# A change to a kernel

A Trainium2 kernel in raw Bass. Each change is traced through the code before it is run; then its result is given, and at the end why.

## The inputs

From the reference program:

~~~python
D_MODEL = 1024
BATCH = 1
SEQ = 256
DEPTH = 2
N_MIXERS = 3
GRID_W = 64
Q_BLOCK = 128
EPS = 1e-6
D_FF = 2816
FFN_RES = 0.5
DIFF_HEAD_DIM = 64
DIFF_HEADS = D_MODEL // (2 * DIFF_HEAD_DIM)
ROPE_THETA = 500000.0
ROPE_DIMS = DIFF_HEAD_DIM // 4
NA_HEAD_DIM = 64
NA_HEADS = D_MODEL // NA_HEAD_DIM
NA_WIN_H = 8
NA_WIN_W = 16
GQA_HEAD_DIM = 64
GQA_Q_HEADS = D_MODEL // GQA_HEAD_DIM
GQA_KV_HEADS = GQA_Q_HEADS // 4
AXIAL_THETA = 10000.0
N_A = len(range(0, DEPTH, N_MIXERS))
N_B = len(range(1, DEPTH, N_MIXERS))
N_C = len(range(2, DEPTH, N_MIXERS))
DEPTH_2 = 1
HEAD_DIM = 64
N_MOBA_HEADS = 8
N_FOX_HEADS = 8
MOBA_WIDTH = N_MOBA_HEADS * HEAD_DIM
FOX_WIDTH = N_FOX_HEADS * HEAD_DIM
MOBA_BLOCK = 256
MOBA_TOPK = 3
Q_CHUNK = 128
ROPE_DIM = HEAD_DIM // 4
D_FF_2 = 11 * D_MODEL // 4
CONV_WIDTH = 3
NORM_EPS = 1e-6
N_BRANCH = 2
NEG_INF = -1e30
IN_SPLITS = (MOBA_WIDTH, MOBA_WIDTH, MOBA_WIDTH, FOX_WIDTH, FOX_WIDTH, FOX_WIDTH, N_FOX_HEADS, N_BRANCH * D_MODEL)
def setup_inputs(seed=0):
    out = dict(first_inputs(seed))
    for name, value in second_inputs(seed + 1).items():
        if name != "x":
            out[name + "_2"] = value
    return out
def setup_inputs(seed=0):
    import zlib
    import numpy as np
    out = dict(_drawn_inputs(seed))
    spreads = {}
    factors = {'attn_norm_g_2': 8.0,
     'b_forget_2': 8.0,
     'b_gate_2': 5.538,
     'moba_q_norm_g_2': 8.0,
     'moba_k_norm_g_2': 8.0,
     'fox_q_norm_g_2': 8.0,
     'fox_k_norm_g_2': 8.0,
     'ffn_norm_g_2': 6.829,
     'ffn_conv_b_2': 8.0}
    for name, (base, spread) in spreads.items():
        noise = np.random.default_rng([zlib.crc32(name.encode()), seed]).standard_normal(out[name].shape)
        drawn = base * np.exp(spread * noise) if base else spread * noise
        out[name] = __import__('jax').numpy.asarray(drawn.astype(out[name].dtype))
    for name, factor in factors.items():
        out[name] = (out[name] * factor).astype(out[name].dtype)
    return out
~~~

## The kernel

This version passes the check below. Parts that the changes do not touch are left out, as marked.

~~~python
from contextlib import ExitStack
import concourse.bass as bass
from concourse import mybir
F32 = mybir.dt.float32
F32R = mybir.dt.float32r
ALU = mybir.AluOpType
ACT = mybir.ActivationFunctionType
AX_X = mybir.AxisListType.X
P = 128
S = 256
NT = S // P
D = 1024
KT = D // P
# ... lines 14 to 17 left out
RING = 6
DMA2 = 32
UP = KT // 2
# ... lines 21 to 23 left out
GW = 64
GR = S // GW
NAH = 16
# ... lines 27 to 32 stand in the diff
          diff_lambda, diff_subln, na_w_in, na_w_out, na_rpb, attn_norm_g_2, w_in_2, b_forget_2,
          b_gate_2, moba_q_norm_g_2, moba_k_norm_g_2, fox_q_norm_g_2, fox_k_norm_g_2,
# ... lines 35 to 37 left out
    with ctx:
        def sb(name, shape, dt=F32):
            return ctx.enter_context(nc.sbuf_tensor(name, shape, dt))
        def sem(name):
            return ctx.enter_context(nc.semaphore(name))
        raw = sb("raw", [P, RING, 2, 512])
        whi = sb("whi", [P, RING, 2, 512], F32R)
        wlo = sb("wlo", [P, RING, 2, 512], F32R)
        h = sb("h", [P, NT, D])
        xhi = sb("xhi", [P, KT, S], F32R)
        xlo = sb("xlo", [P, KT, S], F32R)
# ... lines 49 to 61 left out
        rowsA = sqa[0:96, 0:P]
        rowsB = sqa[0:B_END, P:2 * P]
        o_sb = qkv[:, :, 0:D]
        gA = sb("gA", [P, 96])
        gB = sb("gB", [P, B_END])
# ... lines 67 to 93 left out
        ident = cst[:, C_ID:C_ID + P]
# ... lines 95 to 111 left out
        ps = ctx.enter_context(nc.psum_tensor("ps", [P, 8, 512], F32))
        Y, Z = 0, 4
        scratch = nc.dram_tensor("rpb_scratch", (240, 127), F32, kind="Internal").ap()
        s_dma = [sem(f"unit_landed{i}") for i in range(RING)]
        s_hi = sem("hi_done")
        s_lo = sem("lo_done")
        s_used = sem("unit_used")
        s_cst = sem("ident_landed")
        s_cst2 = sem("consts_landed")
# ... lines 121 to 127 stand in the diff
        s_gev = sem("gains_ready")
        s_gp = sem("post_gain_landed")
        s_src = sem("xt_source_ready")
        s_tr = sem("xt_transposed")
        s_xh = sem("xt_hi")
        s_xl = sem("xt_lo")
# ... lines 134 to 196 left out
        def bank(b, t=0, w=2):
# ... lines 198 to 200 left out
        def slot(n0):
            return n0 % RING
        def load(sp, n0, it, dsts_srcs):
            s = slot(n0)
            sp.wait_ge(s_lo, n0 + 1 + RING * it)
            for dst, src in dsts_srcs(raw[:, s]):
                sp.dma_start(dst, src).then_inc(s_dma[s], 16)
        def hi(act, n0, it=0):
            if isinstance(it, int) and n0 + RING * it >= N_UNITS:
                return
            s = slot(n0)
            act.wait_ge(s_dma[s], DMA2 * (n0 // RING + 1) + DMA2 * it)
            act.wait_ge(s_used, n0 + 1 + RING * it)
            nc.scalar.copy(whi[:, s], raw[:, s]).then_inc(s_hi, 1)
        def lo(dve, n0, it=0):
            if isinstance(it, int) and n0 + RING * it >= N_UNITS:
                return
            s = slot(n0)
            dve.wait_ge(s_hi, n0 + 1 + RING * it)
            nc.vector.tensor_tensor(wlo[:, s], raw[:, s], whi[:, s].bitcast(F32), ALU.subtract).then_inc(s_lo, 1)
        def mm3(outs, ahi, alo, s, i, start, stop):
            last = None
            for t in range(NT):
                c = slice(t * P, (t + 1) * P)
                nc.tensor.matmul(outs[t], ahi[:, c], whi[:, s, i], start=start, stop=False)
                nc.tensor.matmul(outs[t], ahi[:, c], wlo[:, s, i], start=False, stop=False)
# ... lines 227 to 251 stand in the diff
            last.then_inc(s_used, 1)
        def row_unit(pe, n0, it, ahi, alo, base, start, stop, between=None):
            s = slot(n0)
            pe.wait_ge(s_lo, RING + n0 + 1 + RING * it)
            for i in range(2):
                last = mm3([ps[:, base + i], ps[:, base + 2 + i]], ahi, alo, s, i, start, stop)
                if i == 0 and between is not None:
                    between()
            last.then_inc(s_used, 1)
        def last_rows(pe, n0, acts, base, ready=None):
            for u in range(2):
                pe.wait_ge(s_lo, RING + n0 + u + 1)
            for idx, u in ((0, 0), (1, 0), (0, 1), (1, 1), (2, 0), (2, 1), (3, 0), (3, 1)):
# ... lines 265 to 272 left out
                last = nc.tensor.matmul(o, alo[:, c], whi[:, w, i], start=False, stop=u == 1)
                if idx == 3:
                    last.then_inc(s_used, 1)
                elif u == 1:
                    last.then_inc(s_yt, 1)
        def y_bank(eng, yt, last, idx):
            if idx < 3:
                eng.wait_ge(s_yt, 3 * (yt - 1) + idx + 1)
            else:
                eng.wait_ge(s_used, used(last))
        def keep_warm(pe, count, out_):
            for _ in range(count):
                nc.tensor.matmul(out_, ident, ident, start=True, stop=True)
        def xt_pe(pe, r, src, reverse=False, base=Z):
# ... lines 287 to 306 stand in the diff
                if gain is None:
                    ins = nc.scalar.copy(xhi[:, 2 * b:2 * b + 2, :].rearrange("p k c -> p (k c)"), ps[:, base + b])
                else:
                    for i in range(2):
                        ins = nc.scalar.activation(xhi[:, 2 * b + i], ps[:, base + b, i * S:(i + 1) * S], ACT.Copy,
                                                   scale=gain(2 * b + i))
                ins.then_inc(s_xh, 1)
                if b == 1 and late is not None:
# ... lines 315 to 321 stand in the diff
                                                  ALU.subtract)
                else:
                    for i in range(2):
                        ins = nc.vector.scalar_tensor_tensor(
                            out=xlo[:, 2 * b + i], in0=ps[:, base + b, i * S:(i + 1) * S], scalar=gain(2 * b + i),
                            in1=xhi[:, 2 * b + i].bitcast(F32), op0=ALU.mult, op1=ALU.subtract)
                ins.then_inc(s_xl, 1)
                if b in (1, 3) and late is not None:
                    lo(dve, late - (b == 1))
        def gainA(layer, j):
            return lambda k: gA[:, (layer * 6 + j) * KT + k:(layer * 6 + j) * KT + k + 1]
        def gainB(c0):
            return lambda k: gB[:, c0 + k:c0 + k + 1]
# ... lines 335 to 340 left out
        class Steps:
            def __init__(self, eng, s):
                self.eng, self.s, self.n = eng, s, 0
            def done(self, ins):
                ins.then_inc(self.s, 1)
                self.n += 1
                self.eng.wait_ge(self.s, self.n)
        def rstd(steps, out_, ss, n, factor=1.0):
            g = 1.0 / (factor * factor)
            w = out_.shape[-1]
            steps.done(nc.gpsimd.tensor_scalar(out_, ss, g / n, EPS * g, ALU.mult, ALU.add))
            return nc.gpsimd.tensor_tensor(out_, out_, nh[:, 0:w], ALU.pow)
# ... lines 353 to 367 stand in the diff
            pool.wait_ge(s_kz, 2 * m + 1)
            nc.gpsimd.memset(kT1[0:HD], 0.0).then_inc(s_kz, 1)
            pool.wait_ge(s_kz, 2 * m + 2)
        def post_pool(pool, steps, q, factor):
            for t in range(NT):
                pool.wait_ge(s_ssy, 4 * q + 2 * t + 2)
# ... lines 374 to 390 stand in the diff
                body(it)
            if not more:
                body(NCH - 2)
        def gu_unit(sp, n0, it, j, c, wg, wu):
            def parts(dst):
                return [(dst[:, :, 0:FC], wg.rearrange("(k p) f -> p k f", p=P)[:, 2 * j:2 * j + 2, bass.ds(c * FC, FC)]),
                        (dst[:, :, FC:2 * FC], wu.rearrange("(k p) f -> p k f", p=P)[:, 2 * j:2 * j + 2, bass.ds(c * FC, FC)])]
            load(sp, n0, it, parts)
        def down_unit(sp, n0, it, w, row):
# ... lines 400 to 408 stand in the diff
                for j in range(2):
                    down_unit(sp, n0 + 8 + j, it, wd, it * FC + j * P)
            if gain is not None:
# ... lines 412 to 423 stand in the diff
            def body(it, start):
                pe.wait_ge(s_htl, b + 2 * it + 2)
                if early and not start:
                    row_unit(pe, n0 + 8, it, thi[:, 0], tlo[:, 0], Y, start, False, lambda: turn(it + 1))
                else:
                    row_unit(pe, n0 + 8, it, thi[:, 0], tlo[:, 0], Y, start, False)
                    turn(it + 1)
                row_unit(pe, n0 + 9, it, thi[:, 1], tlo[:, 1], Y, False, False)
            body(0, True)
            with pe.Fori(1, NCH - 1) as it:
                gate_up(pe, n0 + 4, it)
                body(it, False)
            if early:
                keep_warm(pe, 6, ps[:, Z, 0:P])
            pe.wait_ge(s_htl, b + 2 * NCH - 1)
            last_rows(pe, n0 + 64, [(thi[:, j], tlo[:, j]) for j in range(2)], Y, (s_htl, b + 2 * NCH))
        def rows_used(eng, n0, c, j):
# ... lines 441 to 447 stand in the diff
                for j in range(2):
                    for t in range(NT):
# ... lines 450 to 456 stand in the diff
                act.wait_ge(s_used, used(last))
                for t in range(NT):
                    nc.scalar.activation(silu[:, t], ps[:, base + t, 0:FC], ACT.Silu, scale=rx[:, t:t + 1]).then_inc(s_si, 1)
            def hidden(c, j):
# ... lines 461 to 463 left out
                nc.scalar.copy(thi[:, j], ps[:, Z + 2 + j, 0:S]).then_inc(s_hth, 1)
# ... lines 465 to 471 stand in the diff
            def body(it):
                for j in range(3):
                    hi(act, n0 + RING + 4 + j, it)
# ... lines 475 to 480 left out
        def ffn_dve(dve, f, n0):
            b = NCH * f
            def gated(c, base=Z):
                for t in range(NT):
                    dve.wait_ge(s_si, 2 * b + 2 * c + t + 1)
                    nc.vector.scalar_tensor_tensor(out=hs[:, t], in0=ps[:, base + t, FC:2 * FC], scalar=rx[:, t:t + 1],
                                                   in1=silu[:, t], op0=ALU.mult, op1=ALU.mult).then_inc(s_hc, 1)
            def hidden(c, j):
                dve.wait_ge(s_hth, 2 * b + 2 * c + j + 1)
                nc.vector.tensor_tensor(tlo[:, j], ps[:, Z + 2 + j, 0:S], thi[:, j].bitcast(F32),
# ... lines 491 to 497 stand in the diff
            def body(it):
                for j in range(3):
                    lo(dve, n0 + RING + 4 + j, it)
# ... lines 501 to 511 left out
        def row_sp(sp, n0, w, rows):
# ... lines 513 to 525 stand in the diff
        def tops_dve(dve, n0, units=range(UP)):
            for j in units:
                lo(dve, n0 + RING + j)
        def evac_act(act, m, n0, e, r, order):
            act.wait_ge(s_used, used(n0 + UP * e + 3))
            if e == 0:
                act.wait_ge(s_rx, r + 1)
            nc.scalar.activation(qkv[:, 0, order[e] * 512:(order[e] + 1) * 512], ps[:, chunk_bank(e)], ACT.Copy,
                                 scale=rx[:, 0:1]).then_inc(s_qa, 1)
        def evac_dve(dve, m, n0, e, r, order):
            dve.wait_ge(s_used, used(n0 + UP * e + 3))
            if e == 0:
                dve.wait_ge(s_rx, r + 1)
            nc.vector.tensor_scalar(qkv[:, 1, order[e] * 512:(order[e] + 1) * 512], ps[:, chunk_bank(e) + 1],
                                    rx[:, 1:2], None, ALU.mult).then_inc(s_qv, 1)
        def proj_pe(pe, n0, r, kts, base, first=0, early=True):
            plain = kts - 2 if early else kts
            for j in range(plain):
                if first + j == 0:
# ... lines 545 to 554 stand in the diff
        TASKS = [(p, t) for t in range(NT) for p in range(8)]
        NTASK = len(TASKS)
        NEX = 3
# ... lines 558 to 564 left out
        def qk_turn(pe, m, kind, which):
            for bk in range(4):
                if which == 1:
                    pe.wait_ge(s_qta, 4 * m + bk + 1)
                for p in (2 * bk, 2 * bk + 1):
                    c0 = qk_cols(kind, p)[which]
                    for t in range(NT):
                        o = ps[:, Y + bk, (p % 2) * S + t * P:(p % 2) * S + (t + 1) * P]
                        a = qkv[:, t, c0:c0 + P]
                        if kind == "na" and which == 0:
                            ins = nc.tensor.matmul(o, a, flip, start=True, stop=True)
                        else:
                            ins = nc.tensor.transpose(o, a, ident)
                ins.then_inc(s_qt, 1)
# ... lines 579 to 593 left out
        def attn_pe(pe, m, kind, between):
# ... lines 595 to 605 left out
            def scores(i):
# ... lines 607 to 612 left out
                for c in range(2):
                    o = ps[:, Z + i % 2, c * S:c * S + w]
                    fox = kind == "b2" and p >= 4
                    ins = nc.tensor.matmul(o, qT[:, p, t * P:(t + 1) * P], (kT, kT1)[c][:, p, 0:w], start=True, stop=not fox)
# ... lines 617 to 698 left out
        def attn_dve(dve, steps, m, kind, between):
# ... lines 700 to 723 left out
            for i in range(NTASK + 1):
# ... lines 725 to 743 left out
                if i >= 1 and kind == "diff":
# ... lines 745 to 750 left out
                    nc.vector.scalar_tensor_tensor(out=ex[:, j % NEX, 0], in0=ex[:, j % NEX, 1], scalar=wgt[:, 1:2],
                                                   in1=ex[:, j % NEX, 0], op0=ALU.mult, op1=ALU.add).then_inc(s_a, 1)
# ... lines 753 to 764 left out
        def rope_dve(dve, steps, c0, groups):
            tmp = [qT[:, 0:4, :].rearrange("p k c -> p (k c)")[:, 0:groups * 16].rearrange("p (g c) -> p g c", c=16),
                   qT[:, 4:8, :].rearrange("p k c -> p (k c)")[:, 0:groups * 16].rearrange("p (g c) -> p g c", c=16)]
            for t in range(NT):
# ... lines 769 to 773 left out
                steps.done(nc.vector.tensor_tensor(tmp[1][:, :, 0:8], v[:, :, 8:16], nsin, ALU.mult))
                steps.done(nc.vector.tensor_tensor(tmp[1][:, :, 8:16], v[:, :, 0:8], psin, ALU.mult))
                last = nc.vector.tensor_tensor(v[:, :, 0:16], tmp[0], tmp[1], ALU.add)
# ... lines 777 to 787 stand in the diff
                pe.wait_ge(s_ug, 2 * c + 2)
                for g in range(2):
                    for j in range(2):
                        for t in range(NT):
                            ins = nc.tensor.transpose(ps[:, Z + 2 + g, j * S + t * P:j * S + (t + 1) * P],
                                                      ug[:, t, g * FC + j * P:g * FC + (j + 1) * P], ident)
                ins.then_inc(s_ut, 1)
            ffn_pe_with(pe, 4, n0, 11, turn, early=True)
        def conv_ffn_act(act):
            n0 = n["f4"]
            def copy_up(last, base=Z):
                act.wait_ge(s_used, used(last))
                for t in range(NT):
                    nc.scalar.activation(ug[:, t], ps[:, base + t], ACT.Copy, scale=rx[:, t:t + 1]).then_inc(s_ug, 1)
            def conv(c):
                act.wait_ge(s_ut, c + 1)
                act.wait_ge(s_cw, c + 1)
                for j in range(2):
                    nc.scalar.activation(cv0[:, j], ps[:, Z + 3, j * S:(j + 1) * S], ACT.Identity,
                                         scale=cw[:, 2, j:j + 1], bias=cw[:, 3, j:j + 1]).then_inc(s_c0, 1)
# ... lines 808 to 810 left out
            def hidden(c, j):
                act.wait_ge(s_cc, 2 * c + j + 1)
                rows_used(act, n0, c, j)
                nc.scalar.copy(thi[:, j], cv2[:, j]).then_inc(s_hth, 1)
# ... lines 815 to 821 stand in the diff
            hidden(0, 1)
# ... lines 823 to 832 left out
        def conv_ffn_dve(dve, steps):
            b, n0 = NCH * 4, n["f4"]
            taps = gB[:, B_CONV:B_END].rearrange("p (k f) -> p k f", k=TAPS + 1)
            def conv(c):
# ... lines 837 to 839 left out
                for j in range(2):
                    nc.vector.scalar_tensor_tensor(out=cv0[:, j, 1:S], in0=ps[:, Z + 3, j * S:(j + 1) * S - 1],
                                                   scalar=cw[:, 1, j:j + 1], in1=cv0[:, j, 1:S],
                                                   op0=ALU.mult, op1=ALU.add).then_inc(s_t1, 1)
# ... lines 844 to 875 left out
        ffn_w = [(ffn1_wg[0], ffn1_wu[0], ffn1_wd[0]), (ffn2_wg[0], ffn2_wu[0], ffn2_wd[0]),
# ... lines 877 to 880 left out
        def post_gain(sp, q):
            if q >= 1:
                sp.wait_ge(s_src, POST_SRC[q - 1])
            i, j = POST[q]
            sp.dma_start(gpost[:], norm_g[i, j:j + 1, :].broadcast_to([P, D])).then_inc(s_gp, 16)
# ... lines 886 to 895 stand in the diff
            ffn_sp(sp, n["f1"], *ffn_w[1], 2)
            ffn_sp(sp, n["f2"], *ffn_w[2], 3)
# ... lines 898 to 908 left out
            for idx in range(4):
                t, c = idx // 2, slice((idx % 2) * 512, (idx % 2 + 1) * 512)
                sp.wait_ge(s_src, FINAL_SRC - 3 + idx)
# ... lines 912 to 914 left out
        def _(pool):
            steps = Steps(pool, s_p)
            pool.dma_start(rowsB[B_ATTN:B_ATTN + 8], attn_norm_g_2.rearrange("a (k c) -> (a k) c", c=P)).then_inc(s_rowsB, 16)
            pool.dma_start(rowsB[B_FFN:B_FFN + 8], ffn_norm_g_2.rearrange("a (k c) -> (a k) c", c=P)).then_inc(s_rowsB, 16)
            pool.dma_start(rowsB[B_SUB:B_SUB + 1], diff_subln).then_inc(s_rowsB, 16)
# ... lines 920 to 931 left out
            for r in range(GR):
                t, half = r // 2, r % 2
                for kr in range(GR):
                    src = bass.AP(scratch.tensor, (7 - r + kr) * 127, [[1, GW], [15 * 127, NAH], [1, GW]])
# ... lines 936 to 955 left out
            for i in range(NAP):
                t, rows = i // (NAP // NT), NAH * GR * NT // NAP
                pool.wait_ge(s_used, used(n["f1"] + 3 * i))
# ... lines 959 to 968 left out
            pool.dma_start(bgate, b_gate_2.rearrange("a b c -> a (b c)").broadcast_to([P, 2 * D])).then_inc(s_aux2, 16)
# ... lines 970 to 979 left out
                rstd(steps, ro[:, t], sso[:, t], HD).then_inc(s_ro, 1)
# ... lines 981 to 1002 stand in the diff
                    evac_act(act, m, n0, e, r, IN_ORDER)
# ... lines 1004 to 1009 left out
                def between(i):
                    if i == 2:
                        evac_act(act, m, n0, 5, r, IN_ORDER)
# ... lines 1013 to 1019 stand in the diff
            attn_act(act, 0, "diff", qkv_act(0, n["qkv0"], 1))
            act.wait_ge(s_sub, 1)
# ... lines 1022 to 1049 stand in the diff
            for e in range(4):
                tops_act(act, n0 + UP * e)
# ... lines 1052 to 1064 left out
            nc.scalar.activation(lf[:, 1], lf[:, 1], ACT.Exp, scale=-1.0).then_inc(s_fe, 1)
# ... lines 1066 to 1069 left out
            nc.scalar.copy(cH, ps[:, Y, 0:S]).then_inc(s_fh, 1)
# ... lines 1071 to 1084 left out
            for j in range(7):
                hi(act, n["bra"] + RING + j)
# ... lines 1087 to 1093 stand in the diff
        def _(dve):
# ... lines 1095 to 1109 stand in the diff
                    evac_dve(dve, m, n0, e, r, IN_ORDER)
                if rotate:
# ... lines 1112 to 1119 left out
                def between(i):
                    if i == 2:
                        evac_dve(dve, m, n0, 5, r, IN_ORDER)
# ... lines 1123 to 1129 stand in the diff
            nc.vector.tensor_reduce(lam[:, 0:2], lamp[:], AX_X, ALU.add).then_inc(s_lsum, 1)
            dve.wait_ge(s_lexp, 1)
            steps.done(nc.vector.tensor_tensor(lam[:, 5:6], lam[:, 3:4], lam[:, 2:3], ALU.subtract))
            steps.done(nc.vector.tensor_scalar(lam[:, 4:5], lam[:, 5:6], -LAM_INIT, None, ALU.add))
            dve.wait_ge(s_gev, 2)
            nc.vector.tensor_scalar(gB[:, B_SUB:B_SUB + 1], gB[:, B_SUB:B_SUB + 1], 1.0 - LAM_INIT, None,
                                    ALU.mult).then_inc(s_sub, 1)
            attn_dve(dve, steps, 0, "diff", qkv_dve(0, n["qkv0"], 1, True))
# ... lines 1138 to 1166 stand in the diff
            nc.vector.tensor_tensor(wfx[:, :, 8:16], wf[:], wfx[:, :, 0:8].bitcast(F32), ALU.subtract).then_inc(s_wfl, 1)
            for e in range(4):
# ... lines 1169 to 1180 left out
            def gate_logits(c):
                dve.wait_ge(s_used, used(ng + UP * c + 3))
# ... lines 1183 to 1237 left out
            dve.wait_ge(s_used, used(n["bra"] + 3))
# ... lines 1239 to 1243 left out
            for idx in range(4):
                t, c = idx // 2, slice((idx % 2) * 512, (idx % 2 + 1) * 512)
                y_bank(dve, 7, n["brb"] + 3, idx)
                if idx >= 2:
                    dve.wait_ge(s_src, 36 + idx - 1)
                steps.done(nc.vector.tensor_tensor(sqa[:, c], gates[:, t, D + (idx % 2) * 512:D + (idx % 2 + 1) * 512], ps[:, Y + idx], ALU.mult))
                nc.vector.tensor_tensor(osb[:, t, c], osb[:, t, c], sqa[:, c], ALU.add).then_inc(s_src, 1)
# ... lines 1251 to 1273 stand in the diff
                pe.wait_ge(s_qa, 6 * m + 4)
                pe.wait_ge(s_qv, 6 * m + 4)
# ... lines 1276 to 1278 left out
                chunk_pe(pe, m, n0, 5, range(2, 3))
                def between(i):
# ... lines 1281 to 1299 stand in the diff
                if c < 2:
                    pe.wait_ge(s_qa, 17 + c)
                    pe.wait_ge(s_qv, 17 + c)
                else:
# ... lines 1304 to 1310 stand in the diff
                for k in range(KT):
# ... lines 1312 to 1319 stand in the diff
            forget_logits(1)
            chunk_pe(pe, 2, n0, 5, range(UP))
            gate_pe(0, range(UP))
            pe.wait_ge(s_fv, 3)
            for t in range(NT):
                ins = nc.tensor.matmul(ps[:, Y, 0:S], lf4[:, t], tri[:, t], start=t == 0, stop=t == NT - 1)
            ins.then_inc(s_fc, 1)
# ... lines 1327 to 1336 left out
                    gate_pe(3, range(3, UP))
# ... lines 1338 to 1348 stand in the diff
    c = np.zeros((P, C_END), np.float32)
# ... lines 1350 to 1393 left out
~~~

## The check

Each version is built for the chip and then run in the instruction-level simulator with its race detector on. The run must end, and the outputs must be finite and agree with the reference within bounds. A version can fail by a data race, a semaphore race, a deadlock, NaN or inf, wrong values, a read of memory that it has not written, or a refusal by the build. The simulator fills memory that was never written with NaN and refuses most reads of bytes that still belong to an earlier tile. The race detector takes semaphore waits and drains, with what follows from them, as order. Queue order serves between TensorE's matmuls and transposes, except in the row-tile case below; on another engine it does not order a compute instruction's write after an earlier compute instruction's read, whatever the distance. It also counts as data races, when nothing orders them, two engines on one PSUM bank and 32-partition quadrant, reads included; two matmuls from different row tiles of one tiling mode into one bank and quadrant; and two Pool instructions in which different Q7 cores both read or both write the same 16 partitions, the cores being counted from each operand's start partition. A wait on an engine's compute instruction covers its earlier compute instructions. Most reads of SBUF or PSUM bytes last written under another tensor's name are refused, padding included.

## Change 1, to the kernel above

~~~diff
--- before.py
+++ after.py
@@ -27,6 +27,8 @@
 MASKED = -1e30
 TAPS = 3
 NAP = 16
+SPLIT = (0, 1, 3, 4, 5, 7, 8, 11)
+XB = [sum(8 if q in SPLIT else 4 for q in range(r)) for r in range(12)]
 C_ID, C_ROPE, C_WIN, C_CAUS, C_TRI, C_FLIP, C_HEAD, C_END = 0, 128, 192, 256, 384, 896, 1024, 1032
 B_ATTN, B_FFN, B_SUB, B_CONV, B_END = 0, 8, 16, 17, 17 + 4 * 22
 def build(nc, x, norm_g, ffn1_wg, ffn1_wu, ffn1_wd, ffn2_wg, ffn2_wu, ffn2_wd, diff_w_in, diff_w_out,
@@ -121,7 +123,7 @@
         s_rowsB = sem("rowsB_landed")
         s_idr = sem("f32r_consts_ready")
         s_yt = sem("y_bank_done")
-        s_x = [sem(f"x_landed{t}") for t in range(NT)]
+        s_x = [sem(f"x_landed{i}") for i in range(3)]
         s_rows = sem("rows_landed")
         s_nh = sem("half_exponent_set")
         s_gT = sem("gains_transposed")
@@ -227,25 +229,58 @@
                 last = nc.tensor.matmul(outs[t], alo[:, c], whi[:, s, i], start=False, stop=stop)
             return last
         def rounded_first(pe, r, ins, s):
-            pe.wait_ge(s_xh, 4 * r + 1)
+            pe.wait_ge(s_xh, XB[r] + 1)
             for i, (k, outs, start) in enumerate(ins):
                 for t in range(NT):
                     c = slice(t * P, (t + 1) * P)
                     nc.tensor.matmul(outs[t], xhi[:, k, c], whi[:, s, i], start=start, stop=False)
                     nc.tensor.matmul(outs[t], xhi[:, k, c], wlo[:, s, i], start=False, stop=False)
-            pe.wait_ge(s_xl, 4 * r + 1)
+            pe.wait_ge(s_xl, XB[r] + 1)
             for i, (k, outs, start) in enumerate(ins):
                 for t in range(NT):
                     last = nc.tensor.matmul(outs[t], xlo[:, k, t * P:(t + 1) * P], whi[:, s, i], start=False, stop=False)
             last.then_inc(s_used, 1)
-        def col_unit(pe, n0, it, j, banks, r=None):
+        def half_unit(pe, n0, r, j, t):
+            s, c, o = slot(n0 + j), slice(t * P, (t + 1) * P), ps[:, Y + t]
+            pe.wait_ge(s_hi, n0 + j + 1)
+            pe.wait_ge(s_xh, XB[r] + 4 * t + j + 1)
+            for i in range(2):
+                nc.tensor.matmul(o, xhi[:, 2 * j + i, c], whi[:, s, i], start=j == 0 and i == 0, stop=False)
+            pe.wait_ge(s_xl, XB[r] + 4 * t + j + 1)
+            for i in range(2):
+                nc.tensor.matmul(o, xlo[:, 2 * j + i, c], whi[:, s, i], start=False, stop=False)
+            pe.wait_ge(s_lo, RING + n0 + j + 1)
+            for i in range(2):
+                last = nc.tensor.matmul(o, xhi[:, 2 * j + i, c], wlo[:, s, i], start=False, stop=j == UP - 1 and i == 1)
+            if t == NT - 1:
+                last.then_inc(s_used, 1)
+        def turn_half(pe, r, src, t, b):
+            if r == 0:
+                pe.wait_ge(s_x[2 if t else b], 16)
+            else:
+                pe.wait_ge(s_src, 4 * (r - 1) + 2 * t + b + 1)
+            for k in range(4):
+                ins = nc.tensor.transpose(ps[:, Z + 2 * t + b, k * P:(k + 1) * P],
+                                          src[:, t, (4 * b + k) * P:(4 * b + k + 1) * P], ident)
+            ins.then_inc(s_tr, 1)
+        def first_chunk(pe, n0, r, mid=None):
+            turn_half(pe, r, h, 0, 0)
+            if r == 0:
+                keep_warm(pe, 8, ps[:, Y + 3, 0:P])
+            half_unit(pe, n0, r, 0, 0)
+            turn_half(pe, r, h, 0, 1)
+            half_unit(pe, n0, r, 1, 0)
+            half_unit(pe, n0, r, 2, 0)
+            turn_half(pe, r, h, 1, 0)
+            if mid is not None:
+                mid()
+            half_unit(pe, n0, r, 3, 0)
+            turn_half(pe, r, h, 1, 1)
+            for j in range(UP):
+                half_unit(pe, n0, r, j, 1)
+        def col_unit(pe, n0, it, j, banks):
             s = slot(n0)
             pe.wait_ge(s_lo, RING + n0 + 1 + RING * it)
-            if r is not None and j == 0:
-                outs = [ps[:, b] for b in banks]
-                return rounded_first(pe, r, [(0, outs, True), (1, outs, False)], s)
-            if r is not None:
-                pe.wait_ge(s_xl, 4 * r + j + 1)
             for i in range(2):
                 k = 2 * j + i
                 last = mm3([ps[:, b] for b in banks], xhi[:, k], xlo[:, k], s, i, k == 0, k == KT - 1)
@@ -287,20 +322,33 @@
             if base == Y:
                 pe.wait_ge(s_src, 4 * r)
             for t in range(NT):
-                if r == 0:
-                    pe.wait_ge(s_x[t], 16)
-                elif t:
+                if t:
                     keep_warm(pe, 6, ps[:, base + 3, P:2 * P])
                 for k in range(KT):
-                    if r and k % 4 == 0:
+                    if k % 4 == 0:
                         pe.wait_ge(s_src, 4 * (r - 1) + 2 * t + k // 4 + 1)
                     o = ps[:, base + k // 2, (k % 2) * S + t * P:(k % 2) * S + (t + 1) * P]
                     a = src[:, t, k * P:(k + 1) * P]
                     ins = nc.tensor.matmul(o, a, flip, start=True, stop=True) if reverse else nc.tensor.transpose(o, a, ident)
                     if t == NT - 1 and k % 2 == 1:
                         ins.then_inc(s_tr, 1)
-            if r == 0:
-                keep_warm(pe, 8, ps[:, Y + 2, 0:P])
+        def split_act(act, r, gain, t, b):
+            act.wait_ge(s_tr, 4 * r + 2 * t + b + 1)
+            for k in range(4):
+                ins = nc.scalar.activation(xhi[:, 4 * b + k, t * P:(t + 1) * P], ps[:, Z + 2 * t + b, k * P:(k + 1) * P],
+                                           ACT.Copy, scale=gain(4 * b + k))
+                if k % 2:
+                    ins.then_inc(s_xh, 1)
+        def split_dve(dve, r, gain, t, b):
+            for k in range(4):
+                if k % 2 == 0:
+                    dve.wait_ge(s_xh, XB[r] + 4 * t + 2 * b + k // 2 + 1)
+                c = slice(t * P, (t + 1) * P)
+                ins = nc.vector.scalar_tensor_tensor(
+                    out=xlo[:, 4 * b + k, c], in0=ps[:, Z + 2 * t + b, k * P:(k + 1) * P], scalar=gain(4 * b + k),
+                    in1=xhi[:, 4 * b + k, c].bitcast(F32), op0=ALU.mult, op1=ALU.subtract)
+                if k % 2:
+                    ins.then_inc(s_xl, 1)
         def xt_act(act, r, gain, late=None, base=Z):
             for b in range(4):
                 act.wait_ge(s_tr, 4 * r + b + 1)
@@ -315,7 +363,7 @@
                     hi(act, late)
         def xt_dve(dve, r, gain, late=None, base=Z):
             for b in range(4):
-                dve.wait_ge(s_xh, 4 * r + b + 1)
+                dve.wait_ge(s_xh, XB[r] + b + 1)
                 if gain is None:
                     ins = nc.vector.tensor_tensor(xlo[:, 2 * b:2 * b + 2, :].rearrange("p k c -> p (k c)"), ps[:, base + b],
                                                   xhi[:, 2 * b:2 * b + 2, :].rearrange("p k c -> p (k c)").bitcast(F32),
@@ -353,15 +401,21 @@
         def pre_pool(pool, steps, r):
             pool.wait_ge(s_ssx, 2 * r + 2)
             rstd(steps, rx[:], ssx[:], D).then_inc(s_rx, 1)
-        def post_act(act, q, yt, last, factor):
+        def post_act(act, q, yt, last, factor, r, gain):
             for idx in range(4):
                 t, i = idx // 2, idx % 2
+                if idx == 3:
+                    split_act(act, r, gain, 0, 0)
                 y_bank(act, yt, last, idx)
                 if idx >= 2:
                     act.wait_ge(s_ssy, 4 * q + idx - 1)
                 nc.scalar.activation(sqa[:, i * 512:(i + 1) * 512], ps[:, Y + idx], ACT.Square,
                                      scale=D ** -0.5 / factor, accum_out=ssy[:, t, i:i + 1]).then_inc(s_ssy, 1)
+            split_act(act, r, gain, 0, 1)
             hi(act, last - 1 + RING)
+            for b in range(2):
+                split_act(act, r, gain, 1, b)
+            hi(act, last + RING)
         def zero_pool(pool, m, r):
             pool.wait_ge(s_rx, r + 1)
             nc.gpsimd.memset(kT[HD:P], 0.0).then_inc(s_kz, 1)
@@ -374,17 +428,23 @@
                 steps.done(nc.gpsimd.tensor_scalar(ry[:, t:t + 1], ssy[:, t, 0:1], ssy[:, t, 1:2], EPS / (factor * factor),
                                                    ALU.add, ALU.add))
                 nc.gpsimd.tensor_tensor(ry[:, t:t + 1], ry[:, t:t + 1], nh[:, 0:1], ALU.pow).then_inc(s_ry, 1)
-        def post_dve(dve, steps, q, last):
+        def post_dve(dve, steps, q, last, r, gain):
             dve.wait_ge(s_gp, 16 * (q + 1))
             for t in range(NT):
                 cols = [slice(0, 512), slice(512, 1024)]
                 for i in range(2):
                     dve.wait_ge(s_ssy, 4 * q + 2 * t + i + 1)
                     steps.done(nc.vector.tensor_tensor(osb[:, t, cols[i]], ps[:, Y + 2 * t + i], gpost[:, cols[i]], ALU.mult))
+                if t:
+                    split_dve(dve, r, gain, 0, 1)
                 dve.wait_ge(s_ry, 2 * q + t + 1)
                 for i in range(2):
                     nc.vector.scalar_tensor_tensor(out=h[:, t, cols[i]], in0=osb[:, t, cols[i]], scalar=ry[:, t:t + 1],
                                                    in1=h[:, t, cols[i]], op0=ALU.mult, op1=ALU.add).then_inc(s_src, 1)
+                split_dve(dve, r, gain, t, 0)
+            split_dve(dve, r, gain, 1, 1)
+            for j in range(2):
+                lo(dve, last - 1 + j + RING)
         def chunks(eng, n0, body):
             more = n0 + 66 < N_UNITS
             with eng.Fori(0, NCH - 1 if more else NCH - 2) as it:
@@ -400,9 +460,11 @@
             def parts(dst):
                 return [(dst[:, i], w[bass.ds(row, P), i * 512:(i + 1) * 512]) for i in range(2)]
             load(sp, n0, it, parts)
-        def ffn_sp(sp, n0, wg, wu, wd, gain=None):
+        def ffn_sp(sp, n0, wg, wu, wd, gain=None, after=None):
             for j in range(UP):
                 gu_unit(sp, n0 + j, 0, j, 0, wg, wu)
+                if after is not None:
+                    after(j)
             with sp.Fori(0, NCH - 1) as it:
                 for j in range(UP):
                     gu_unit(sp, n0 + 4 + j, it, j, it + 1, wg, wu)
@@ -412,12 +474,12 @@
                 post_gain(sp, gain)
             for j in range(2):
                 down_unit(sp, n0 + 64 + j, 0, wd, (NCH - 1) * FC + j * P)
-        def gate_up(pe, n0, it, units=range(UP), r=None, base=Z):
+        def gate_up(pe, n0, it, units=range(UP)):
             for j in units:
-                col_unit(pe, n0 + j, it, j, [base, base + 1], r)
-        def ffn_pe_with(pe, f, n0, r, turn, early=False):
+                col_unit(pe, n0 + j, it, j, [Z, Z + 1])
+        def ffn_pe_with(pe, f, n0, r, turn, early=False, mid=None):
             b = 2 * NCH * f
-            gate_up(pe, n0, 0, r=r, base=Y + 2)
+            first_chunk(pe, n0, r, mid)
             gate_up(pe, n0 + 4, 0, range(2))
             turn(0)
             gate_up(pe, n0 + 4, 0, range(2, UP))
@@ -441,7 +503,7 @@
             if isinstance(c, int) and c == 0:
                 return
             eng.wait_ge(s_used, used(n0 + 8 + j) - RING + RING * c)
-        def ffn_pe(pe, f, n0, r):
+        def ffn_pe(pe, f, n0, r, mid=None):
             b = NCH * f
             def hidden_t(c):
                 pe.wait_ge(s_hc, 2 * b + 2 * c + 2)
@@ -450,7 +512,7 @@
                         ins = nc.tensor.transpose(ps[:, Z + 2 + j, t * P:(t + 1) * P],
                                                   hs[:, t, j * P:(j + 1) * P], ident)
                 ins.then_inc(s_ht, 1)
-            ffn_pe_with(pe, f, n0, r, hidden_t)
+            ffn_pe_with(pe, f, n0, r, hidden_t, mid=mid)
         def ffn_act(act, f, n0, r):
             b = NCH * f
             def swish(last, base=Z):
@@ -465,7 +527,7 @@
             for j in range(3):
                 hi(act, n0 + RING + j)
             act.wait_ge(s_rx, r + 1)
-            swish(n0 + 3, Y + 2)
+            swish(n0 + 3, Y)
             hi(act, n0 + RING + 3)
             hidden(0, 0)
             hidden(0, 1)
@@ -491,7 +553,7 @@
                                         ALU.subtract).then_inc(s_htl, 1)
             for j in range(3):
                 lo(dve, n0 + RING + j)
-            gated(0, Y + 2)
+            gated(0, Y)
             lo(dve, n0 + RING + 3)
             hidden(0, 0)
             hidden(0, 1)
@@ -513,13 +575,13 @@
             for j in range(rows // P):
                 down_unit(sp, n0 + j, 0, w, j * P)
         def chunk_bank(e):
-            return Y + 2 if e == 0 else Z + 2 * (e % 2)
-        def chunk_pe(pe, m, n0, e, units, r=None):
+            return Y if e == 0 else Z + 2 * (e % 2)
+        def chunk_pe(pe, m, n0, e, units):
             if e >= 2:
                 pe.wait_ge(s_qa, 6 * m + e - 1)
                 pe.wait_ge(s_qv, 6 * m + e - 1)
             for j in units:
-                col_unit(pe, n0 + UP * e + j, 0, j, [chunk_bank(e), chunk_bank(e) + 1], r)
+                col_unit(pe, n0 + UP * e + j, 0, j, [chunk_bank(e), chunk_bank(e) + 1])
         def tops_act(act, n0, units=range(UP)):
             for j in units:
                 hi(act, n0 + RING + j)
@@ -545,10 +607,10 @@
                     pe.wait_ge(s_lo, RING + n0 + 1)
                     rounded_first(pe, r, [(0, [ps[:, base + i], ps[:, base + 2 + i]], True) for i in range(2)], slot(n0))
                     continue
-                pe.wait_ge(s_xl, 4 * r + (first + j) // 2 + 1)
+                pe.wait_ge(s_xl, XB[r] + (first + j) // 2 + 1)
                 row_unit(pe, n0 + j, 0, xhi[:, first + j], xlo[:, first + j], base, j == 0, j == kts - 1)
             if early:
-                pe.wait_ge(s_xl, 4 * r + (first + kts - 1) // 2 + 1)
+                pe.wait_ge(s_xl, XB[r] + (first + kts - 1) // 2 + 1)
                 last_rows(pe, n0 + plain, [(xhi[:, first + j], xlo[:, first + j]) for j in (plain, plain + 1)], base)
         IN_ORDER = [0, 1, 2, 3, 4, 5]
         B2_ORDER = [0, 1, 3, 4, 2, 5]
@@ -777,11 +839,17 @@
                 if t == 0:
                     steps.done(last)
             last.then_inc(s_qr, 1)
-        def add_dve(dve, yt, last):
+        def add_dve(dve, yt, last, split=lambda t, b: None):
             for idx in range(4):
+                if idx == 2:
+                    split(0, 0)
+                if idx == 3:
+                    split(0, 1)
                 c = slice((idx % 2) * 512, (idx % 2 + 1) * 512)
                 y_bank(dve, yt, last, idx)
                 nc.vector.tensor_tensor(h[:, idx // 2, c], h[:, idx // 2, c], ps[:, Y + idx], ALU.add).then_inc(s_src, 1)
+            for b in range(2):
+                split(1, b)
         def conv_ffn_pe(pe):
             n0 = n["f4"]
             def turn(c):
@@ -815,7 +883,7 @@
             act.wait_ge(s_rx, 8)
             for j in range(3):
                 hi(act, n0 + RING + j)
-            copy_up(n0 + 3, Y + 2)
+            copy_up(n0 + 3, Y)
             hi(act, n0 + RING + 3)
             conv(0)
             hidden(0, 0)
@@ -886,10 +954,13 @@
         @block.sync
         def _(sp):
             sp.dma_start(cst[:, 0:P], const_pack[:, 0:P]).then_inc(s_cst, 16)
-            sp.dma_start(rowsA, norm_g.rearrange("i j (k c) -> (i j k) c", c=P)).then_inc(s_rows, 16)
-            for t in range(NT):
-                sp.dma_start(h[:, t], x[0, t * P:(t + 1) * P, :]).then_inc(s_x[t], 16)
-            ffn_sp(sp, n["f0"], *ffn_w[0], 0)
+            sp.dma_start(h[:, 0, 0:512], x[0, 0:P, 0:512]).then_inc(s_x[0], 16)
+            def load_x(j):
+                if j == 0:
+                    sp.dma_start(h[:, 0, 512:D], x[0, 0:P, 512:D]).then_inc(s_x[1], 16)
+                if j == 2:
+                    sp.dma_start(h[:, 1], x[0, P:S, :]).then_inc(s_x[2], 16)
+            ffn_sp(sp, n["f0"], *ffn_w[0], 0, load_x)
             chunk_sp(sp, n["qkv0"], diff_w_in[0], [512 * c for c in range(6)])
             post_gain(sp, 1)
             row_sp(sp, n["out0"], diff_w_out[0], D)
@@ -981,22 +1052,27 @@
             pre_pool(pool, steps, 7)
         @block.scalar
         def _(act):
+            act.dma_start(rowsA, norm_g.rearrange("i j (k c) -> (i j k) c", c=P)).then_inc(s_rows, 16)
             act.wait_ge(s_gT, 1)
-            nc.scalar.copy(gA[:], ps[:, Y, 0:96]).then_inc(s_gev, 1)
+            nc.scalar.copy(gA[:], ps[:, Y + 2, 0:96]).then_inc(s_gev, 1)
             act.wait_ge(s_gev, 1)
+            split_act(act, 0, gainA(0, 0), 0, 0)
             hi(act, 0)
-            xt_act(act, 0, gainA(0, 0), 1)
-            for i in range(2, 4):
-                hi(act, i)
+            split_act(act, 0, gainA(0, 0), 0, 1)
+            hi(act, 1)
+            hi(act, 2)
+            for b in range(2):
+                split_act(act, 0, gainA(0, 0), 1, b)
+            hi(act, 3)
             act.wait_ge(s_gT, 2)
-            nc.scalar.copy(gB[:], ps[:, Y + 1, 0:B_END]).then_inc(s_gev, 1)
-            for t in range(NT):
-                act.wait_ge(s_x[t], 16)
+            nc.scalar.copy(gB[:], ps[:, Y + 2, P:P + B_END]).then_inc(s_gev, 1)
+            for s in s_x:
+                act.wait_ge(s, 16)
             pre_act(act, 0)
             for i in range(4, RING):
                 hi(act, i)
             ffn_act(act, 0, n["f0"], 0)
-            post_act(act, 0, 1, n["f0"] + 65, 0.5)
+            post_act(act, 0, 1, n["f0"] + 65, 0.5, 1, gainA(0, 2))
             def qkv_act(m, n0, r):
                 for e in range(5):
                     tops_act(act, n0 + UP * e)
@@ -1013,7 +1089,6 @@
                     if i == 4:
                         tops_act(act, n0 + UP * 5, range(3, UP))
                 return between
-            xt_act(act, 1, gainA(0, 2), n["f0"] + 65 + RING)
             pre_act(act, 1)
             act.wait_ge(s_lsum, 1)
             nc.scalar.activation(lam[:, 2:4], lam[:, 0:2], ACT.Exp).then_inc(s_lexp, 1)
@@ -1022,28 +1097,23 @@
             xt_act(act, 2, gain_sub)
             for j in range(6):
                 hi(act, n["out0"] + RING + j)
-            post_act(act, 1, 2, n["out0"] + 7, 1.0)
-            xt_act(act, 3, gainA(0, 4), n["out0"] + 7 + RING)
+            post_act(act, 1, 2, n["out0"] + 7, 1.0, 3, gainA(0, 4))
             pre_act(act, 2)
             ffn_act(act, 1, n["f1"], 2)
-            post_act(act, 2, 3, n["f1"] + 65, 0.5)
-            xt_act(act, 4, gainA(1, 0), n["f1"] + 65 + RING)
+            post_act(act, 2, 3, n["f1"] + 65, 0.5, 4, gainA(1, 0))
             pre_act(act, 3)
             ffn_act(act, 2, n["f2"], 3)
-            post_act(act, 3, 4, n["f2"] + 65, 0.5)
-            xt_act(act, 5, gainA(1, 2), n["f2"] + 65 + RING)
+            post_act(act, 3, 4, n["f2"] + 65, 0.5, 5, gainA(1, 2))
             pre_act(act, 4)
             attn_act(act, 1, "na", qkv_act(1, n["qkv1"], 4))
             xt_act(act, 6, None)
             for j in range(6):
                 hi(act, n["out1"] + RING + j)
-            post_act(act, 4, 5, n["out1"] + 7, 1.0)
-            xt_act(act, 7, gainA(1, 4), n["out1"] + 7 + RING)
+            post_act(act, 4, 5, n["out1"] + 7, 1.0, 7, gainA(1, 4))
             pre_act(act, 5)
             ffn_act(act, 3, n["f3"], 5)
-            post_act(act, 5, 6, n["f3"] + 65, 0.5)
+            post_act(act, 5, 6, n["f3"] + 65, 0.5, 8, gainB(B_ATTN))
             n0, ng = n["qkv2"], n["gates"]
-            xt_act(act, 8, gainB(B_ATTN), n["f3"] + 65 + RING)
             pre_act(act, 6)
             act.wait_ge(s_wf, 16)
             nc.scalar.copy(wfx[:, :, 0:8], wf[:]).then_inc(s_wfh, 1)
@@ -1087,7 +1157,10 @@
             xt_act(act, 10, None, n["brb"] + RING + 3)
             for j in range(7):
                 hi(act, n["out2"] + RING + j)
-            xt_act(act, 11, gainB(B_FFN), n["out2"] + RING + 7)
+            for t in range(NT):
+                for b in range(2):
+                    split_act(act, 11, gainB(B_FFN), t, b)
+            hi(act, n["out2"] + RING + 7)
             pre_act(act, 7)
             conv_ffn_act(act)
         @block.vector
@@ -1095,15 +1168,20 @@
             steps = Steps(dve, s_v)
             dve.sem_inc(s_lo, RING)
             dve.wait_ge(s_gev, 1)
+            split_dve(dve, 0, gainA(0, 0), 0, 0)
             lo(dve, 0)
-            xt_dve(dve, 0, gainA(0, 0), 2)
+            split_dve(dve, 0, gainA(0, 0), 0, 1)
+            lo(dve, 1)
+            lo(dve, 2)
+            for b in range(2):
+                split_dve(dve, 0, gainA(0, 0), 1, b)
             for i in range(3, RING):
                 lo(dve, i)
             dve.wait_ge(s_cst, 16)
             dve.wait_ge(s_cst2, 16)
             dve.wait_ge(s_rx, 1)
             ffn_dve(dve, 0, n["f0"])
-            post_dve(dve, steps, 0, n["f0"] + 65)
+            post_dve(dve, steps, 0, n["f0"] + 65, 1, gainA(0, 2))
             def qkv_dve(m, n0, r, rotate):
                 for e in range(4):
                     tops_dve(dve, n0 + UP * e)
@@ -1123,7 +1201,6 @@
                     if i in (4, 6, 8):
                         lo(dve, n0 + UP * 5 + RING + i // 2 - 1)
                 return between
-            xt_dve(dve, 1, gainA(0, 2), n["f0"] + 65 + RING)
             dve.wait_ge(s_lam, 16)
             steps.done(nc.vector.tensor_tensor(lamp[:], lamv[:].rearrange("p (a b) c -> p a b c", b=2)[:, :, 0],
                                                lamv[:].rearrange("p (a b) c -> p a b c", b=2)[:, :, 1], ALU.mult))
@@ -1138,29 +1215,24 @@
             xt_dve(dve, 2, gain_sub)
             for j in range(6):
                 lo(dve, n["out0"] + RING + j)
-            post_dve(dve, steps, 1, n["out0"] + 7)
-            xt_dve(dve, 3, gainA(0, 4), n["out0"] + 7 + RING)
+            post_dve(dve, steps, 1, n["out0"] + 7, 3, gainA(0, 4))
             dve.wait_ge(s_rx, 3)
             ffn_dve(dve, 1, n["f1"])
-            post_dve(dve, steps, 2, n["f1"] + 65)
-            xt_dve(dve, 4, gainA(1, 0), n["f1"] + 65 + RING)
+            post_dve(dve, steps, 2, n["f1"] + 65, 4, gainA(1, 0))
             dve.wait_ge(s_rx, 4)
             ffn_dve(dve, 2, n["f2"])
-            post_dve(dve, steps, 3, n["f2"] + 65)
-            xt_dve(dve, 5, gainA(1, 2), n["f2"] + 65 + RING)
+            post_dve(dve, steps, 3, n["f2"] + 65, 5, gainA(1, 2))
             between = qkv_dve(1, n["qkv1"], 4, False)
             dve.wait_ge(s_nar, NAP)
             attn_dve(dve, steps, 1, "na", between)
             xt_dve(dve, 6, None)
             for j in range(6):
                 lo(dve, n["out1"] + RING + j)
-            post_dve(dve, steps, 4, n["out1"] + 7)
-            xt_dve(dve, 7, gainA(1, 4), n["out1"] + 7 + RING)
+            post_dve(dve, steps, 4, n["out1"] + 7, 7, gainA(1, 4))
             dve.wait_ge(s_rx, 6)
             ffn_dve(dve, 3, n["f3"])
-            post_dve(dve, steps, 5, n["f3"] + 65)
+            post_dve(dve, steps, 5, n["f3"] + 65, 8, gainB(B_ATTN))
             n0, ng = n["qkv2"], n["gates"]
-            xt_dve(dve, 8, gainB(B_ATTN), n["f3"] + 65 + RING)
             nc.vector.tensor_copy(identr, ident).then_inc(s_idr, 1)
             nc.vector.tensor_copy(causr, caus).then_inc(s_idr, 1)
             dve.wait_ge(s_wfh, 1)
@@ -1251,23 +1323,25 @@
             xt_dve(dve, 10, None, n["brb"] + RING + 3)
             for j in range(6):
                 lo(dve, n["out2"] + RING + j)
-            add_dve(dve, 8, n["out2"] + 7)
-            xt_dve(dve, 11, gainB(B_FFN), n["out2"] + RING + 7)
+            add_dve(dve, 8, n["out2"] + 7, lambda t, b: split_dve(dve, 11, gainB(B_FFN), t, b))
+            for j in (6, 7):
+                lo(dve, n["out2"] + RING + j)
             conv_ffn_dve(dve, steps)
         @block.tensor
         def _(pe):
             pe.sem_inc(s_used, RING)
             pe.wait_ge(s_cst, 16)
-            keep_warm(pe, 5, ps[:, Y + 2, 0:P])
+            keep_warm(pe, 5, ps[:, Y + 3, 0:P])
             pe.wait_ge(s_rows, 16)
-            nc.tensor.transpose(ps[:, Y, 0:96], rowsA, ident[0:96, 0:96]).then_inc(s_gT, 1)
-            xt_pe(pe, 0, h)
-            pe.wait_ge(s_rowsB, 80)
-            nc.tensor.transpose(ps[:, Y + 1, 0:B_END], rowsB, ident[0:B_END, 0:B_END]).then_inc(s_gT, 1)
-            ffn_pe(pe, 0, n["f0"], 0)
+            nc.tensor.transpose(ps[:, Y + 2, 0:96], rowsA, ident[0:96, 0:96]).then_inc(s_gT, 1)
+            def turn_rows():
+                pe.wait_ge(s_rowsB, 80)
+                nc.tensor.transpose(ps[:, Y + 2, P:P + B_END], rowsB, ident[0:B_END, 0:B_END]).then_inc(s_gT, 1)
+            ffn_pe(pe, 0, n["f0"], 0, turn_rows)
             def qkv_pe(m, n0, r, kind):
-                for e in range(5):
-                    chunk_pe(pe, m, n0, e, range(UP), r if e == 0 else None)
+                first_chunk(pe, n0, r)
+                for e in range(1, 5):
+                    chunk_pe(pe, m, n0, e, range(UP))
                 if kind == "diff":
                     pe.wait_ge(s_qr, 1)
                     pe.wait_ge(s_cst2, 16)
@@ -1281,19 +1355,14 @@
                     if i == 2:
                         chunk_pe(pe, m, n0, 5, range(3, UP))
                 return between
-            xt_pe(pe, 1, h)
             attn_pe(pe, 0, "diff", qkv_pe(0, n["qkv0"], 1, "diff"))
             xt_pe(pe, 2, o_sb)
             proj_pe(pe, n["out0"], 2, 8, Y)
-            xt_pe(pe, 3, h)
             ffn_pe(pe, 1, n["f1"], 3)
-            xt_pe(pe, 4, h)
             ffn_pe(pe, 2, n["f2"], 4)
-            xt_pe(pe, 5, h)
             attn_pe(pe, 1, "na", qkv_pe(1, n["qkv1"], 5, "na"))
             xt_pe(pe, 6, o_sb, reverse=True)
             proj_pe(pe, n["out1"], 6, 8, Y)
-            xt_pe(pe, 7, h)
             ffn_pe(pe, 3, n["f3"], 7)
             n0, ng = n["qkv2"], n["gates"]
             def gate_pe(c, units):
@@ -1304,7 +1373,6 @@
                     pe.wait_ge(s_g, 2 * (c - 1))
                 for j in units:
                     col_unit(pe, ng + UP * c + j, 0, j, [Z + 2 * (c % 2), Z + 2 * (c % 2) + 1])
-            xt_pe(pe, 8, h)
             def forget_logits(t):
                 c = slice(t * P, (t + 1) * P)
                 o = ps[:, Y, t * 16:t * 16 + 16]
@@ -1312,8 +1380,9 @@
                     nc.tensor.matmul(o, xhi[:, k, c], wfx[:, k], start=k == 0, stop=False)
                     ins = nc.tensor.matmul(o, xlo[:, k, c], wfx[:, k], start=False, stop=k == KT - 1)
                 ins.then_inc(s_fz, 1)
-            for e in range(4):
-                chunk_pe(pe, 2, n0, e, range(UP), 8 if e == 0 else None)
+            first_chunk(pe, n0, 8)
+            for e in range(1, 4):
+                chunk_pe(pe, 2, n0, e, range(UP))
             pe.wait_ge(s_wfl, 1)
             forget_logits(0)
             chunk_pe(pe, 2, n0, 4, range(UP))
@@ -1338,11 +1407,10 @@
             attn_pe(pe, 2, "b2", between_pe)
             xt_pe(pe, 9, o_sb, base=Y)
             proj_pe(pe, n["bra"], 9, 4, Z, 0, early=False)
-            pe.wait_ge(s_xl, 40)
+            pe.wait_ge(s_xl, XB[9] + 4)
             proj_pe(pe, n["brb"], 9, 4, Y, 4)
             xt_pe(pe, 10, osb)
             proj_pe(pe, n["out2"], 10, 8, Y)
-            xt_pe(pe, 11, h)
             conv_ffn_pe(pe)
 def constants():
     import numpy as np
~~~

### Trace

1. The diff in order:
   - `SPLIT` and `XB` are new count bases for `s_xh`/`s_xl`.
   - `s_x` grows to 3 semaphores.
   - `rounded_first` takes `XB[r]`.
   - `half_unit` is new. It writes bank `Y+t`, reads `xhi`/`xlo`/`whi`/`wlo`, and waits on `s_hi`, `s_xh`, `s_xl`, `s_lo`.
   - `turn_half` is new. It writes bank `Z+2t+b` and increments `s_tr`.
   - `first_chunk` is new, and `col_unit` loses `r`.
   - `xt_pe` loses its r == 0 branches.
   - `split_act`/`split_dve` are new, with two increments of `s_xh`/`s_xl` each.
   - `post_act`, `post_dve` and `add_dve` now contain the splits.
   - `ffn_sp` gets `after`, and the x load is cut in three.
   - The first gate/up and first qkv chunk move from `Y+2` to `Y`.
   - `rowsA` is loaded from the scalar queue, and the gain transposes go to bank `Y+2`.
   - The openings of the scalar, vector and tensor streams are rewritten.

2. Count bases. With `SPLIT = (0, 1, 3, 4, 5, 7, 8, 11)`, `XB` = 0, 8, 16, 20, 28, 36, 44, 48, 56, 64, 68, 72. `split_act` increments at k = 1 and 3, giving XB+4t+2b+1 and +2. `half_unit` waits for `XB[r] + 4 * t + j + 1`; j=2, t=0 gives XB+3, the first increment of (0,1), which covers k-tiles 4 and 5. `XB[9] + 4` = 68 is the end of round 9. `s_tr` stays at 4 per round (four `turn_half` calls), so `4 * r` still holds. The counts agree.

3. Does moving the first chunk to banks Y and Y+1 race with the readers of y? In a later round, `half_unit(…, 0, 0)` writes Y only after `s_xh` XB+1. That comes from the scalar engine after its Squares of idx 0, 1 and 2. `turn_half` has waited for `s_src`, which lies after the vector engine's products of Y and Y+1. Both readers are ordered before the write. In round 11, `add_dve` has read Y before its first `s_src`, and Y+1 is written only after `s_src` 44. Closed.

4. Forget logits write bank Y in layer 2, where chunk 0 now also lives. `forget_logits(0)` follows chunk 3, which waited for `s_qa`/`s_qv` at 6m+2. The evacuation of chunk 0 precedes that. Closed.

5. Can the interleaving of a later round stall? Take `post_act` with `n0 = last + 1`.
   - Tensor: `turn_half(0,0)` needs `s_src` 4(r-1)+1, from the vector update of h, which needs Squares 0 and 1 and `s_ry`. The scalar engine gives those Squares before `split_act(0,0)`, and the pool engine gives `s_ry` from them.
   - `half_unit(0)` needs `s_xl` XB+1 from `split_dve(0,0)`, and unit n0 split into hi and lo.
   - Before the post step `hi` and `lo` have reached `last - 2 + RING` = n0+3: for out0, `for j in range(6)` reaches out0+11 = n0+3. Weights n0 to n0+3 are therefore ready before any transpose.
   - The remaining `hi(last - 1 + RING)` = n0+4 needs unit n0-2 used, which is already done.
   No cycle appears there. Round 11 has the same property: `lo` of j < 6 reaches n0+3 before `add_dve`.

6. Round 0 has no earlier step to preload the weights, so its streams are laid side by side. Scalar engine after the gain copy:
   - `split_act(0,0)`, `hi(act, 0)`, `split_act(0,1)`, `hi(act, 1)`, `hi(act, 2)`
   - `for b in range(2): split_act(act, 0, gainA(0, 0), 1, b)`
   - `hi(act, 3)`

   Tensor engine in `first_chunk(pe, 0, 0, mid)`:
   - `turn_half(0,0)` takes `s_tr` to 1, then `half_unit(0,0)`.
   - `turn_half(0,1)` takes `s_tr` to 2, then units 1 and 2 for t=0.
   - `turn_half(1,0)` takes `s_tr` to 3, then `mid()`.
   - `half_unit(pe, n0, r, 3, 0)`, and only then `turn_half(pe, r, h, 1, 1)`.

7. Trips by hand. Unit 0: `s_hi` 1 is met by `hi(0)`, `s_xh` 1 by split (0,0), `s_lo` RING+1 by `lo(dve, 0)`. Units 1 and 2: `s_hi` 2 and 3 are met by `hi(1)` and `hi(2)`, `s_lo` 8 and 9 by `lo(1)` and `lo(2)`. `turn_half(1,0)` then waits for `s_x[2]`, whose DMA is issued after weight unit 2 with nothing circular. `mid` waits for `s_rowsB` 80.

8. Is `s_hi` 4 reachable at `half_unit` j=3, t=0? The line is `pe.wait_ge(s_hi, n0 + j + 1)` = 4. `s_hi` rises once per `hi`, and `lo` waits `n0 + 1 + RING * it`, so it starts at 0 (the preset on the vector queue is for `s_lo`). After `hi(2)` it is 3. The fourth increment is `hi(act, 3)`, placed behind `split_act(…, 1, 1)`, which first executes `act.wait_ge(s_tr, 4 * 0 + 2 * 1 + 1 + 1)` = 4. `s_tr` stands at 3. Its fourth increment is in `turn_half(1,1)`, behind the blocked `half_unit(3,0)` on the tensor queue. Scalar waits for tensor and tensor waits for scalar.

9. Could another stream release either one? The vector stream has `split_dve(1,0)`, then `split_dve(1,1)`, and only then `for i in range(3, RING): lo(dve, i)`. `split_dve(1,1)` waits for `s_xh` 7, which needs the blocked `split_act(1,1)`. `half_unit(3,0)` also wants `s_lo` RING+4 = 10, and that is `lo(dve, 3)`, a second cycle of the same form. Neither the sync stream nor the pool stream's visible work touches `s_tr` or `s_hi`. The Trainium skill's architecture page gives each engine its own instruction stream, synchronised only by semaphores, so a blocked wait holds back the later `hi` in its stream.

10. Startup memory. Bank Y+2 holds `rowsA` at 0:96 and `rowsB` at P:P+105. The second transpose follows `s_xh` waits that come after the gA copy. `keep_warm` uses Y+3, which has no reader. No race is met before the stall.

11. Weighing: the later rounds look consistent because their four weight units are prepared first. The opening round forms a cycle on every schedule, independent of timing, at unit 3 of the first row half. The forecast is a hang at the start, before any output exists.

Verdict before the run: it deadlocks (chance of passing: 3 in 100).

### Result

The version failed with a data race.

~~~text
PsumBankConflict: PSUM bank conflict (core 0): DVE READ(ps) and the earlier Activation READ(ps) both use PSUM bank 4, partitions 0-31, and nothing orders them: the earlier instruction is Activation instruction #6 and engine DVE is only synchronized with Activation instructions through #4.
Prior Instruction I-1156 : ACT Activation out=[dt.float32r@xhi_set+768:[[2048, 128], [1, 128]]] in=[dt.float32@ps_set+2432:[[4096, 128], [1, 128]], 0, dt.float32@gA_set+3:[[96, 128], [1, 1]], 0] func=ActivationFunctionType.Copy  update:S[xt_hi]++1
Current Instruction I-2757 : DVE TensorScalarPtr wait:S[xt_hi]>=1 out=[dt.float32r@xlo_set:[[2048, 128], [1, 128]]] in=[dt.float32@ps_set+2048:[[4096, 128], [1, 128]], dt.float32@gA_set:[[96, 128], [1, 1]], dt.float32@xhi_set:[[2048, 128], [1, 128]]] op0=AluOpType.mult reverse0=False op1=AluOpType.subtract reverse1=False apply_transpose=False is_tensor_scalar_addr=False is_scalar_tensor_tensor=True is_tensor_tensor_scan=False negate_second_output=False 
Prior Instruction Traceback:
  File 
~~~

## Trying a fix

The message names two reads of bank 4, which is `Z` with t=0, b=0. Scalar instruction #6 reads `ps_set+2432`, 384 elements into the bank, so it is k=3 of `split_act`. The vector read at `ps_set+2048` is k=0 of `split_dve` and waits only for `xt_hi` >= 1, which covers k=0 and 1. The new `k // 2 + 1` wait therefore lets the vector engine read the bank while the scalar engine still reads k=2 and 3. A repair can cover both increments of a call: `XB[r] + 4 * t + 2 * b + 2`. Waiting in `split_dve` cures every round and keeps the finer counts for the tensor engine. Steps 8 and 9 also hold: `hi(act, 3)` and `lo(dve, 3)` must precede the split of (1,1).

~~~diff
--- before.py
+++ after.py
@@ -341,7 +341,6 @@
                     ins.then_inc(s_xh, 1)
         def split_dve(dve, r, gain, t, b):
+            dve.wait_ge(s_xh, XB[r] + 4 * t + 2 * b + 2)
             for k in range(4):
-                if k % 2 == 0:
-                    dve.wait_ge(s_xh, XB[r] + 4 * t + 2 * b + k // 2 + 1)
                 c = slice(t * P, (t + 1) * P)
                 ins = nc.vector.scalar_tensor_tensor(
@@ -1062,7 +1061,7 @@
             hi(act, 1)
             hi(act, 2)
+            hi(act, 3)
             for b in range(2):
                 split_act(act, 0, gainA(0, 0), 1, b)
-            hi(act, 3)
             act.wait_ge(s_gT, 2)
             nc.scalar.copy(gB[:], ps[:, Y + 2, P:P + B_END]).then_inc(s_gev, 1)
@@ -1174,7 +1173,8 @@
             lo(dve, 1)
             lo(dve, 2)
+            lo(dve, 3)
             for b in range(2):
                 split_dve(dve, 0, gainA(0, 0), 1, b)
-            for i in range(3, RING):
+            for i in range(4, RING):
                 lo(dve, i)
             dve.wait_ge(s_cst, 16)
~~~

The vector engine now enters a bank only after all four scalar reads of it, and the scalar engine's next split uses another bank. Unit 3 is prepared before either engine needs `turn_half(1,1)`; its load needs `s_lo` 4 against a preset of 6, and `s_used` 4 is preset too. Totals of `s_hi`, `s_lo`, `s_xh` and `s_xl` stay the same. The remaining risk is a later-round fault in left-out lines that this early stop hid. Chance of passing: 83 in 100.

The patched version passed the check.

The pass confirms that the patched version has no race or hang in the simulator; it was not run on a chip. The wait cures the conflict and gives up the vector engine's start after k=1. No run tested the moves of unit 3 alone. The cause's "must precede the split of (1,1)" is too strong: `turn_half(1,1)` ahead of `half_unit(3,0)` would also break the cycle. Both moves go ahead of the (1,0) splits too, earlier than needed.

## Why change 1 failed

The deciding rule is the check's: two engines on one PSUM bank and 32-partition quadrant need an order, reads included, and disjoint columns do not help. Before the change, `xt_act` raised `s_xh` after its last read of `ps[:, base + b]`, so one count released both the `xhi` data and the bank.

The second fault is a cycle of waits: each engine runs its own stream in order, so a signal queued behind a wait cannot help to satisfy that wait.

A chip would be harmed where the reads overlap: the Trainium skill's PSUM page measured ScalarE-read against VectorE-read as `PSUM_COLLISION` with wrong data. This kernel on a chip: not run.

The trace in hindsight. Step 10 went wrong with "No race is met before the stall". It looked at Y+2 and Y+3 only; no step tested banks Z to Z+3 for two readers. Step 1 had written down "bank `Z+2t+b`" and "two increments", yet step 2 checked those increments only as counts. The unchecked assumption was that an increment releasing `xhi` also releases the PSUM bank behind it. Setting `if k % 2` beside `Z + 2 * t + b`, which does not depend on k, would have shown it.

Step 11's "the later rounds look consistent" is false too: every round in `SPLIT` uses this pattern.

The hang of steps 8 and 9 holds by the printed code, though no run showed it. The patched version does not have it, since `hi(act, 3)` and `lo(dve, 3)` now stand ahead of the t=1 splits. The race was reported first because it arises at the first half, before the tensor queue reaches unit 3.

To carry over. When a change makes a semaphore rise partway through an engine's pass over PSUM, list which bank and 32-partition quadrant that engine still reads or writes after each increment, and which the released engine reads or writes next. If two different engines share a bank and quadrant with no order between them, disjoint columns and read-only access do not help.
